# A change to a kernel

A Trainium2 kernel in Tile for eight cores. Each change is traced through the code before it is run; then its result is given, and at the end why.

## The inputs

From the reference program:

~~~python
D_MODEL = 1024
BATCH = 1
SEQ = 2048
DEPTH = 1
HEAD_DIM = 128
DN_HEADS = D_MODEL // 256
DN_WIDTH = DN_HEADS * HEAD_DIM
CONV_WIDTH = 4
CHUNK = 64
SWA_GROUPS = ((128, 1), (512, 4), (2048, 16))
N_GROUPS = 3
SWA_HEADS = D_MODEL // 256
SWA_WIDTH = SWA_HEADS * HEAD_DIM
ROPE_DIM = HEAD_DIM // 4
ROPE_THETA = 500000.0
N_BRANCHES = 2
EPS = 1e-6
NEG_INF = -1e30
IN_SIZES = (3 * DN_WIDTH, DN_WIDTH, DN_HEADS, DN_HEADS,
            N_GROUPS * SWA_WIDTH, N_GROUPS * SWA_WIDTH, N_GROUPS * SWA_WIDTH, SWA_WIDTH,
            N_BRANCHES * D_MODEL)
IN_COLS = sum(IN_SIZES)
kernel_name = "hybrid_gated_deltanet_dilated_swa_block"
_drawn_inputs = setup_float32
def setup_float32(seed: int = 0) -> dict:
    key = jax.random.key(0)
    ks = jax.random.split(key, 13)
    f32 = jnp.float32
    x = jax.random.normal(ks[0], (BATCH, SEQ, D_MODEL), f32)
    norm_w = 1.0 + 0.02 * jax.random.normal(ks[1], (DEPTH, D_MODEL), f32)
    w_in = jax.random.normal(ks[2], (DEPTH, D_MODEL, IN_COLS), f32) * D_MODEL ** -0.5
    conv_w = jax.random.normal(ks[3], (DEPTH, CONV_WIDTH, 1, 3 * DN_WIDTH), f32) * CONV_WIDTH ** -0.5
    dn_a_log = jnp.log(jax.random.uniform(ks[4], (DEPTH, DN_HEADS), f32, 1.0, 16.0))
    dn_dt_bias = 0.1 * jax.random.normal(ks[5], (DEPTH, DN_HEADS), f32)
    dn_norm_w = 1.0 + 0.02 * jax.random.normal(ks[6], (DEPTH, HEAD_DIM), f32)
    q_norm_w = 1.0 + 0.02 * jax.random.normal(ks[7], (DEPTH, N_GROUPS, HEAD_DIM), f32)
    k_norm_w = 1.0 + 0.02 * jax.random.normal(ks[8], (DEPTH, N_GROUPS, HEAD_DIM), f32)
    w_branch_dn = jax.random.normal(ks[9], (DEPTH, DN_WIDTH, D_MODEL), f32) * DN_WIDTH ** -0.5
    w_branch_swa = jax.random.normal(ks[10], (DEPTH, SWA_WIDTH, D_MODEL), f32) * SWA_WIDTH ** -0.5
    w_out = jax.random.normal(ks[11], (DEPTH, D_MODEL, D_MODEL), f32) * D_MODEL ** -0.5
    return {"x": x, "norm_w": norm_w, "w_in": w_in, "conv_w": conv_w, "dn_a_log": dn_a_log,
            "dn_dt_bias": dn_dt_bias, "dn_norm_w": dn_norm_w, "q_norm_w": q_norm_w, "k_norm_w": k_norm_w,
            "w_branch_dn": w_branch_dn, "w_branch_swa": w_branch_swa, "w_out": w_out}
def setup_float32(seed=0):
    import zlib
    import numpy as np
    out = dict(_drawn_inputs(seed))
    spreads = {}
    factors = {'norm_w': 5.165,
     'dn_a_log': 3.44,
     'dn_dt_bias': 8.0,
     'dn_norm_w': 8.0,
     'q_norm_w': 8.0,
     'k_norm_w': 8.0}
    for name, (base, spread) in spreads.items():
        noise = np.random.default_rng([zlib.crc32(name.encode()), seed]).standard_normal(out[name].shape)
        drawn = base * np.exp(spread * noise) if base else spread * noise
        out[name] = __import__('jax').numpy.asarray(drawn.astype(out[name].dtype))
    for name, factor in factors.items():
        out[name] = (out[name] * factor).astype(out[name].dtype)
    return out
def setup_inputs():
    return {k: jnp.asarray(v).astype(jnp.bfloat16) for k, v in setup_float32(0).items()}
~~~

## The kernel

This version passes the check below. Parts that the changes do not touch are left out, as marked.

~~~python
import contextlib
import numpy as np
import ml_dtypes
import concourse.bass as bass
import concourse.tile as tile
from concourse import mybir
from concourse.bass import Dst, RemoteDMATransfer
from concourse.libnrt import PhysicalAddress, get_dma_mask_from_physical
from concourse.libnrt import logical_to_physical_core_id
BF = mybir.dt.bfloat16
F32 = mybir.dt.float32
F16 = mybir.dt.float16
ALU = mybir.AluOpType
AF = mybir.ActivationFunctionType
AX = mybir.AxisListType
GROUPS = [list(range(8))]
NEG = -1e30
SCALE = 128.0 ** -0.5
EPS = 1e-6
C_Q, C_K, C_V, C_Z, C_BA = 0, 512, 1024, 1536, 2048
C_SQ, C_SK, C_SV, C_SZ, C_G = 2056, 3592, 5128, 6664, 7176
def input_shard_spec():
    return {}
# ... lines 24 to 70 left out
def kernel(tc, ins, outs):
# ... lines 72 to 80 left out
    x_in = ins["x"]
    w_in = ins["w_in"][0].rearrange("(k p) c -> p k c", p=128)
    with (
        tc.sbuf_pool(name="const", bufs=1) as cp,
# ... lines 85 to 88 left out
    ):
        def ps(tag, shape=(128, 512), dt=F32, name="ps"):
            return pp.tile(list(shape), dt, tag=tag, name=name, bufs={"pj": 2, "dn": 3, "at": 2, "po": 1}[tag])
        xt = bp.tile([128, 3, 1024], BF, name="xt", tag="xt")
        cb = cp.tile([128, cb_np.shape[1]], BF, name="cb")
        cf = cp.tile([128, cf_np.shape[1]], F32, name="cf")
        pc = cp.tile([128, 97], F32, name="pc")
        pm = cp.tile([128, 256], BF, name="pm")
        rows = cp.tile([63, 128], BF, name="rows")
        idh = cp.tile([128, 128], F16, name="idh")
        w32 = cp.tile([128, 2, 3, 32], BF, name="w32")
        dnp = cp.tile([128, 2, 4], BF, name="dnp")
        xown = x_in[0, bass.ds(pid * 256, 256), :].rearrange("(t p) d -> p t d", p=128)
        nc.sync.dma_start(out=xt[:, 1, :], in_=xown[:, 0])
        nc.scalar.dma_start(out=xt[:, 2, :], in_=xown[:, 1])
        nc.sync.dma_start(out=xt[:, 0, :], in_=x_in[0, bass.ds(((pid + 7) % 8) * 256 + 128, 128), :])
        nc.sync.dma_start(out=idh[:], in_=idh_d[:, :])
        nc.scalar.dma_start(out=cb[:, 0:128], in_=cb_d[:, 0:128])
        nc.sync.dma_start(out=rows[0:8, :], in_=ins["norm_w"][0].rearrange("(k p) -> k p", p=128))
        nc.gpsimd.dma_start(out=rows[8:56, :], in_=ins["conv_w"][0, :, 0, :].rearrange("j (c p) -> (j c) p", p=128))
        nc.gpsimd.dma_start(out=rows[56:57, :], in_=ins["dn_norm_w"][:, :])
        nc.gpsimd.dma_start(out=rows[57:60, :], in_=ins["q_norm_w"][0])
        nc.sync.dma_start(out=rows[60:63, :], in_=ins["k_norm_w"][0])
        nc.sync.dma_start(out=pc[:], in_=pc_d[bass.ds(pid, 1), :, :].rearrange("o p f -> (o p) f"))
        nhalf = cp.tile([128, 16], F32, name="nhalf")
        half = cp.tile([128, 8], F32, name="half")
        nc.gpsimd.memset(nhalf[:], -0.5)
        nc.gpsimd.memset(half[:], 0.5)
        nc.sync.dma_start(out=w32[:, 0], in_=ins["q_norm_w"][0][:, 0:32].partition_broadcast(128))
        nc.sync.dma_start(out=w32[:, 1], in_=ins["k_norm_w"][0][:, 0:32].partition_broadcast(128))
        def late_params():
            nc.sync.dma_start(out=dnp[:, 0], in_=ins["dn_a_log"][0].partition_broadcast(128))
            nc.sync.dma_start(out=dnp[:, 1], in_=ins["dn_dt_bias"][0].partition_broadcast(128))
            nc.sync.dma_start(out=cf[:], in_=cf_d[:, :])
            nc.sync.dma_start(out=cb[:, 128:], in_=cb_d[:, 128:])
            nc.sync.dma_start(out=pm[:], in_=pm_d[bass.ds(pid, 1), :, :].rearrange("o p f -> (o p) f"))
        def CB(k, rows_=128):
            o, n = OB[k]
            return cb[0:rows_, o:o + n]
        def CF(k, rows_=128):
            o, n = OF[k]
            return cf[0:rows_, o:o + n]
        ident = CB("ident")
        def wload(c0, n, eng=None):
            w = wp.tile([128, 8, 512], BF, name="w", tag="w")
            (eng or nc.sync).dma_start(out=w[:, :, 0:n], in_=w_in[:, :, c0:c0 + n])
            return w
        wba = cp.tile([128, 8, 8], BF, name="wba")
        def rstd(dst, ss, scale, eps, n):
            tmp = sp.tile([128, n], F32, name="rs_tmp", tag="rs_tmp%d" % n)
            nc.vector.tensor_scalar(out=tmp[:], in0=ss, scalar1=scale, scalar2=eps, op0=ALU.mult, op1=ALU.add)
            return nc.gpsimd.tensor_tensor(out=dst, in0=tmp[:], in1=nhalf[:, 0:n], op=ALU.pow)
        def after(later, earlier):
            tc.add_manual_dep(later.ins, earlier.ins.name, mybir.DependencyInfo(mybir.DependencyClass.NoSync, mybir.DependencyReason.DATA), reason="issue order")
        pw_ps = ps("at", (128, 64), BF)
        nc.tensor.transpose(pw_ps[:, 0:63], rows[:], ident[0:63, 0:63])
        pw = cp.tile([128, 63], F32, name="pw")
        nc.vector.tensor_copy(out=pw[:], in_=pw_ps[:, 0:63])
        junk = cp.tile([128, 128], BF, name="junk")
        xsq = bp.tile([128, 3072], BF, name="xsq", tag="ao")
        xh = bp.tile([128, 3, 1024], F16, name="xh", tag="gz1")
        xss = cp.tile([128, 3], F32, name="xss")
        xr = cp.tile([128, 3], F32, name="xr")
        for t in (1, 2, 0):
            if t == 2:
                nc.vector.scalar_tensor_tensor(out=xsq[:, t * 1024:(t + 1) * 1024], in0=xt[:, t, :], scalar=1.0, in1=xt[:, t, :], op0=ALU.mult, op1=ALU.mult, accum_out=xss[:, t:t + 1])
            else:
                nc.scalar.activation(out=xsq[:, t * 1024:(t + 1) * 1024], in_=xt[:, t, :], func=AF.Square, accum_out=xss[:, t:t + 1])
        xpow = rstd(xr[:], xss[:], 1.0 / 1024, EPS, 3)
        nc.vector.tensor_tensor(out=xr[:, 0:1], in0=xr[:, 0:1], in1=pc[:, 96:97], op=ALU.mult)
        for t in (1, 2, 0):
            nc.vector.tensor_scalar(out=xh[:, t, :], in0=xt[:, t, :], scalar1=xr[:, t:t + 1], scalar2=None, op0=ALU.mult)
        hT = bp.tile([128, 8, 384], F16, name="hT", tag="hT")
        for k2 in range(4):
            hp = ps("at", (128, 2, 384), F16)
            for t in (1, 2, 0):
                for i in range(2):
                    nc.tensor.transpose(hp[:, i, t * 128:(t + 1) * 128], xh[:, t, (2 * k2 + i) * 128:(2 * k2 + i + 1) * 128], idh[:])
            k = 2 * k2
            nc.scalar.activation(out=hT[:, k, :], in_=hp[:, 0, :], func=AF.Copy, scale=pw[:, k:k + 1])
            nc.vector.tensor_scalar(out=hT[:, k + 1, :], in0=hp[:, 1, :], scalar1=pw[:, k + 1:k + 2], scalar2=None, op0=ALU.mult)
        rtab = bp.tile([128, 2, 3, 3, 2, 32], F16, name="rtab", tag="rt")
        ctab, stab = rtab[:, 0], rtab[:, 1]
        for t in (1, 2, 0):
            for qk in range(2):
# ... lines 174 to 176 left out
                w2 = w32[:, qk, :, 16:32]
                after(nc.gpsimd.tensor_tensor(out=ctab[:, t, :, qk, 0:16], in0=w1, in1=cosb, op=ALU.mult), xpow)
                after(nc.gpsimd.tensor_tensor(out=ctab[:, t, :, qk, 16:32], in0=w2, in1=cosb, op=ALU.mult), xpow)
                after(nc.gpsimd.tensor_tensor(out=stab[:, t, :, qk, 16:32], in0=w1, in1=sinb, op=ALU.mult), xpow)
                nc.vector.scalar_tensor_tensor(out=stab[:, t, :, qk, 0:16], in0=w2, scalar=-1.0, in1=sinb, op0=ALU.mult, op1=ALU.mult)
        weff = cp.tile([128, 3], F32, name="weff")
        nc.vector.tensor_tensor(out=weff[:], in0=pw[:, 57:60], in1=pw[:, 60:63], op=ALU.mult)
        nc.vector.memset(weff[0:32, :], 1.0)
        def own(k, t):
            return hT[:, k, 128 + t * 128:256 + t * 128]
        a2a_in = {1: bp.tile([128, 8, 384], F16, name="a2a_in1", tag="gz1"), 2: bp.tile([128, 8, 384], F16, name="a2a_in2", tag="gz2")}
        ao = bp.tile([128, 8192], F16, name="ao", tag="ao")
        a2a_out = {g: ao[:, (g - 1) * 3072:g * 3072].rearrange("d (r f) -> d r f", r=8) for g in (1, 2)}
        back_in = ao[:, 6144:8192].rearrange("d (r f) -> d r f", r=8)
        qT0 = bp.tile([128, 4, 256], F16, name="qT0")
        kT0 = bp.tile([128, 4, 384], F16, name="kT0")
        v0 = bp.tile([128, 3, 512], F16, name="v0")
        last_proj = [None]
        def qk_tile(g, t, wq, wk):
            qks = (0, 1) if t else (1,)
            raw = sp.tile([128, 2, 4, 128], F16, name="raw", tag="raw", bufs=3)
            ssq = sp.tile([128, 2, 4], F32, name="ssq", tag="ssq")
# ... lines 199 to 208 left out
            ra = sp.tile([128, 2, 4, 32], F32, name="ra", tag="ra", bufs=1)
            rb = sp.tile([128, 2, 4, 32], F32, name="rb", tag="rb", bufs=1)
            rc = sp.tile([128, 2, 4, 32], F32, name="rc", tag="rc", bufs=1)
            def tb(tab, a, b):
                return tab[:, t, g, sl, a:b].unsqueeze(2).broadcast_to([128, n2, 4, b - a])
            nc.gpsimd.tensor_tensor(out=ra[:, sl], in0=raw[:, sl, :, 0:32], in1=tb(ctab, 0, 32), op=ALU.mult)
            nc.gpsimd.tensor_tensor(out=rb[:, sl, :, 0:16], in0=raw[:, sl, :, 16:32], in1=tb(stab, 0, 16), op=ALU.mult)
            nc.gpsimd.tensor_tensor(out=rb[:, sl, :, 16:32], in0=raw[:, sl, :, 0:16], in1=tb(stab, 16, 32), op=ALU.mult)
            nc.gpsimd.tensor_tensor(out=rc[:, sl], in0=ra[:, sl], in1=rb[:, sl], op=ALU.add)
            rq = sp.tile([128, 2, 4], F32, name="rq", tag="rq")
            rstd(rq[:, sl, :].rearrange("p a b -> p (a b)"), ssq[:, sl, :].rearrange("p a b -> p (a b)"), 1.0 / 128, EPS, 4 * n2)
            xn = sp.tile([128, 2, 4, 128], F16, name="xn", tag="xn")
            nc.vector.tensor_tensor(out=xn[:, sl, :, 32:128], in0=raw[:, sl, :, 32:128], in1=rq[:, sl, :].unsqueeze(3).broadcast_to([128, n2, 4, 96]), op=ALU.mult)
            nc.vector.tensor_tensor(out=xn[:, sl, :, 0:32], in0=rc[:, sl], in1=rq[:, sl, :].unsqueeze(3).broadcast_to([128, n2, 4, 32]), op=ALU.mult)
            def transposed():
                tp = ps("at", (128, 2, 4, 128), F16)
                for qk in qks:
                    for h in range(4):
                        after(nc.tensor.transpose(tp[:, qk, h, :], xn[:, qk, h, :], idh[:]), last_proj[0])
                return tp
            return transposed
        def swa():
            for g in (2, 1):
                wq = wload(C_SQ + g * 512, 512)
                wk = wload(C_SK + g * 512, 512)
                wv = wload(C_SV + g * 512, 512)
                buf = a2a_in[g][:].rearrange("d (h p) (s i) -> d s h p i", p=2, s=3)
                def put(t, tp):
                    i0 = 64 * (t - 1)
                    src = tp[:].rearrange("d s h (i p) -> d s h p i", p=2)
                    for h2 in range(2):
                        hsl = slice(h2 * 2, h2 * 2 + 2)
                        nc.scalar.activation(out=buf[:, 0, hsl, :, i0:i0 + 64], in_=src[:, 0, hsl], func=AF.Copy)
                        nc.vector.tensor_scalar(out=buf[:, 1, hsl, :, i0:i0 + 64], in0=src[:, 1, hsl], scalar1=weff[:, g:g + 1], scalar2=None, op0=ALU.mult)
                t1 = qk_tile(g, 1, wq, wk)
                yield
                t2 = qk_tile(g, 2, wq, wk)
                put(1, t1())
                yield
                for hh in range(2):
                    pj = ps("pj", (128, 2, 256))
                    for h2 in range(2):
                        h = hh * 2 + h2
                        for k in range(8):
                            last_proj[0] = nc.tensor.matmul(pj[:, h2, :], lhsT=wv[:, k, h * 128:(h + 1) * 128], rhs=hT[:, k, 128:384], start=(k == 0), stop=(k == 7))
                    nc.vector.tensor_copy(out=buf[:, 2, hh * 2:hh * 2 + 2], in_=pj[:].rearrange("d h (i p) -> d h p i", p=2))
                put(2, t2())
                with tc.collective(replica_groups=GROUPS, stream="s%d" % g, shared_outs=[a2a_out[g]], sems=1) as cc:
                    (recv,) = cc.sems
                    inc = cc.remote_dma_broadcast_einops(a2a_out[g], a2a_in[g][:], remote_sem=recv, rearrange="R P S F -> S P R F")
                    cc.wait_inc(recv, inc, acquire=[a2a_out[g]])
                yield "sent"
            wq = wload(C_SQ, 512)
            wk = wload(C_SK, 512)
            wv = wload(C_SV, 512)
            def put0(t, tp):
                if t:
                    nc.scalar.activation(out=qT0[:, :, (t - 1) * 128:t * 128], in_=tp[:, 0], func=AF.Copy)
                nc.vector.tensor_scalar(out=kT0[:, :, t * 128:(t + 1) * 128], in0=tp[:, 1], scalar1=weff[:, 0:1], scalar2=None, op0=ALU.mult)
            prev = None
            for t in (0, 1, 2):
                pend = qk_tile(0, t, wq, wk)
                if prev:
                    put0(t - 1, prev())
                prev = pend
                yield
            for t in (0, 1, 2):
                pj = ps("pj")
                for k in range(8):
                    last_proj[0] = nc.tensor.matmul(pj[:], lhsT=hT[:, k, t * 128:(t + 1) * 128], rhs=wv[:, k, :], start=(k == 0), stop=(k == 7))
                nc.scalar.activation(out=v0[:, t, :], in_=pj[:], func=AF.Copy)
                if t == 1:
                    put0(2, prev())
                yield
        fill = swa()
        sent = 0
        while sent < 2:
            sent += next(fill) == "sent"
            if sent == 0 and late_params:
                nc.sync.dma_start(out=wba[:], in_=w_in[:, :, C_BA:C_BA + 8])
                late_params()
                late_params = None
        ba_ps = ps("at", (128, 2, 8))
        for t in range(2):
            for k in range(8):
                nc.tensor.matmul(ba_ps[:, t, :], lhsT=own(k, t), rhs=wba[:, k, :], start=(k == 0), stop=(k == 7))
        sc = cp
        ba = sc.tile([128, 2, 8], F32, name="ba")
        nc.vector.tensor_copy(out=ba[:], in_=ba_ps[:])
        th = sc.tile([128, 2, 4], F32, name="th")
        nc.scalar.activation(out=th[:], in_=ba[:, :, 0:4], func=AF.Tanh, scale=0.5)
        beta = sc.tile([128, 8], F32, name="beta")
        nc.vector.tensor_scalar(out=beta[:], in0=th[:].rearrange("p a b -> p (a b)"), scalar1=0.5, scalar2=0.5, op0=ALU.mult, op1=ALU.add)
        sb = sc.tile([128, 8], F32, name="sb")
        nc.gpsimd.tensor_tensor(out=sb[:], in0=beta[:], in1=half[:], op=ALU.pow)
        ea = sc.tile([128, 4], F32, name="ea")
        nc.scalar.activation(out=ea[:], in_=dnp[:, 0, :], func=AF.Exp)
        av = sc.tile([128, 2, 4], F32, name="av")
        nc.vector.tensor_tensor(out=av[:], in0=ba[:, :, 4:8], in1=dnp[:, 1:2, :].broadcast_to([128, 2, 4]), op=ALU.add)
        an = sc.tile([128, 2, 4], F32, name="an")
        nc.vector.scalar_tensor_tensor(out=an[:], in0=av[:], scalar=-1.0, in1=av[:], op0=ALU.mult, op1=ALU.min)
        ex = sc.tile([128, 2, 4], F32, name="ex")
        nc.scalar.activation(out=ex[:], in_=an[:], func=AF.Exp)
        ln = sc.tile([128, 2, 4], F32, name="ln")
        nc.scalar.activation(out=ln[:], in_=ex[:], func=AF.Ln, bias=1.0)
        spl = sc.tile([128, 2, 4], F32, name="spl")
        nc.vector.scalar_tensor_tensor(out=spl[:], in0=av[:], scalar=0.0, in1=ln[:], op0=ALU.max, op1=ALU.add)
        g0_ = sc.tile([128, 2, 4], F32, name="g0_")
        nc.vector.tensor_tensor(out=g0_[:], in0=spl[:], in1=ea[:].unsqueeze(1).broadcast_to([128, 2, 4]), op=ALU.mult)
        gg = sc.tile([128, 2, 4], F32, name="gg")
        nc.vector.tensor_scalar(out=gg[:], in0=g0_[:], scalar1=-1.0, scalar2=-110.0, op0=ALU.mult, op1=ALU.max)
        with tc.sbuf_pool(name="dnw", bufs=2) as db, contextlib.ExitStack() as stack:
            dp = stack.enter_context(tc.sbuf_pool(name="dna", bufs=2))
            lp1 = stack.enter_context(tc.sbuf_pool(name="late1", bufs=1))
            lp = stack.enter_context(tc.sbuf_pool(name="late", bufs=2))
            diag = bp.tile([128, 48, 128], BF, name="diag", tag="g16")
            for j in range(48):
                if j % 3 == 0:
                    nc.scalar.activation(out=diag[:, j, :], in_=ident, func=AF.Copy, scale=pw[:, 8 + j:9 + j])
                else:
                    (nc.gpsimd if j % 3 == 1 else nc.vector).tensor_scalar(out=diag[:, j, :], in0=ident, scalar1=pw[:, 8 + j:9 + j], scalar2=0.0, op0=ALU.mult, op1=ALU.add)
            rawT = dp.tile([128, 12, 259], BF, name="rawT", bufs=1)
            for s in range(3):
                w = wload(s * 512, 512)
                for c in range(4):
                    pj = ps("pj")
                    for k in range(8):
                        nc.tensor.matmul(pj[:, 0:259], lhsT=w[:, k, c * 128:(c + 1) * 128], rhs=hT[:, k, 125:384], start=(k == 0), stop=(k == 7))
                    if c % 2:
                        nc.scalar.activation(out=rawT[:, s * 4 + c, :], in_=pj[:, 0:259], func=AF.Copy)
                    else:
                        nc.vector.tensor_copy(out=rawT[:, s * 4 + c, :], in_=pj[:, 0:259])
            st_dn = [None, None]
            def dn_chunk(t):
                hs = slice(t * 4, t * 4 + 4)
                tg = dp.tile([128, 4, 128], F32, name="tg", tag="f5", bufs=2)
# ... lines 345 to 350 left out
                gc = dp.tile([128, 4], F32, name="gc", tag="gc")
                nc.vector.tensor_copy(out=gc[:], in_=gcp[:])
                ngc = dp.tile([128, 4], F32, name="ngc", tag="ngc")
                nc.vector.tensor_scalar(out=ngc[:], in0=gc[:], scalar1=-1.0, scalar2=None, op0=ALU.mult)
                dg = dp.tile([128, 4], F32, name="dg", tag="dg")
                nc.vector.tensor_tensor(out=dg[:], in0=gr[:, :, 127], in1=gc[:], op=ALU.subtract)
                egc = dp.tile([128, 4], F32, name="egc", tag="egc")
                edg = dp.tile([128, 4], F32, name="edg", tag="edg")
                egl = bp.tile([128, 4], F32, name="egl%d" % t)
# ... lines 360 to 362 left out
                egr = dp.tile([128, 4, 128], BF, name="egr", tag="egr", bufs=1)
                nc.scalar.activation(out=egr[:], in_=gr[:], func=AF.Exp)
                dta = dp.tile([128, 4, 128], F32, name="dta", tag="f5", bufs=2)
                nc.vector.tensor_tensor(out=dta[:], in0=gr[:], in1=CB("ltm").unsqueeze(1).broadcast_to([128, 4, 128]), op=ALU.add)
                DT = dp.tile([128, 4, 128], BF, name="DT", tag="DT", bufs=1)
                for h in range(4):
# ... lines 369 to 371 left out
                for s in range(3):
                    cps = ps("dn")
                    for c in range(4):
                        for j in range(4):
                            nc.tensor.matmul(cps[:, c * 128:(c + 1) * 128], lhsT=rawT[:, s * 4 + c, t * 128 + j:t * 128 + j + 128],
                                             rhs=diag[:, j * 12 + s * 4 + c, :], start=(j == 0), stop=(j == 3))
                    tt = dp.tile([128, 512], F32, name="tt", tag="f5", bufs=2)
                    nc.scalar.activation(out=tt[:], in_=cps[:], func=AF.Tanh, scale=0.5)
                    y = dp.tile([128, 4, 128], BF, name="y", tag="y%d" % s, bufs=1)
                    nc.vector.scalar_tensor_tensor(out=y[:].rearrange("p a b -> p (a b)"), in0=tt[:], scalar=1.0, in1=cps[:], op0=ALU.add, op1=ALU.mult)
                    y2.append(y)
                    yield
                ss = dp.tile([128, 2, 4], F32, name="ssd", tag="ssd")
                for s in range(2):
                    sq = dp.tile([128, 4, 128], BF, name="sq", tag="b5")
                    nc.vector.tensor_tensor(out=sq[:], in0=y2[s][:], in1=y2[s][:], op=ALU.mult)
                    nc.vector.tensor_reduce(out=ss[:, s, :], in_=sq[:], axis=AX.X, op=ALU.add)
                rr = dp.tile([128, 8], F32, name="rr", tag="rr")
                rstd(rr[:], ss[:].rearrange("p a b -> p (a b)"), 1.0, 4 * EPS, 8)
                rk = dp.tile([128, 4], F32, name="rk", tag="rk")
                nc.vector.tensor_tensor(out=rk[:], in0=rr[:, 4:8], in1=sb[:, hs], op=ALU.mult)
                qh = dp.tile([128, 4, 128], BF, name="qh", tag="qh", bufs=1)
                kt = dp.tile([128, 4, 128], BF, name="kt", tag="kt", bufs=1)
                vk = db.tile([128, 4, 2, 128], BF, name="vk", tag="vk", bufs=2)
                kd = bp.tile([128, 4, 128], BF, name="kd%d" % t)
# ... lines 397 to 404 left out
                for h in range(4):
                    nc.tensor.transpose(tp[:, h, 0, :], kt[:, h, :], ident)
                    nc.tensor.transpose(tp[:, h, 1, :], qh[:, h, :], ident)
                kqT = dp.tile([128, 4, 2, 128], BF, name="kqT", tag="kqT", bufs=1)
                nc.scalar.activation(out=kqT[:], in_=tp[:], func=AF.Copy)
                qgT = bp.tile([128, 4, 128], BF, name="qgT%d" % t)
                nc.vector.tensor_tensor(out=qgT[:], in0=kqT[:, :, 1, :], in1=egr[:], op=ALU.mult)
                yield
                LT = dp.tile([128, 4, 128], BF, name="LT", tag="LT", bufs=1)
                AT = bp.tile([128, 4, 128], BF, name="AT%d" % t)
# ... lines 415 to 425 left out
                L = db.tile([128, 4, 128], BF, name="L", tag="L")
                nc.scalar.activation(out=L[:], in_=lp[:], func=AF.Copy)
                def bc(k):
                    return CB(k).unsqueeze(1).broadcast_to([128, 4, 128])
                nL = {}
                def make_nl(s):
                    nL[s] = db.tile([128, 4, 128], BF, name="nL", tag="nL%d" % t, bufs=2)
                    nc.gpsimd.tensor_tensor(out=nL[s][:], in0=L[:], in1=bc("nm%d" % s), op=ALU.mult)
                T = db.tile([128, 4, 128], BF, name="T", tag="T%d" % t, bufs=2)
                TT = db.tile([128, 4, 128], BF, name="TT", tag="TT%d" % t, bufs=2)
                t0 = dp.tile([128, 4, 128], BF, name="t0", tag="b5")
                nc.vector.tensor_tensor(out=t0[:], in0=L[:], in1=bc("nm1"), op=ALU.mult)
                nc.vector.tensor_tensor(out=T[:], in0=t0[:], in1=bc("ident"), op=ALU.add)
                t1 = dp.tile([128, 4, 128], BF, name="t1", tag="b5")
                nc.vector.tensor_tensor(out=t1[:], in0=LT[:], in1=bc("nmT1"), op=ALU.mult)
                nc.vector.tensor_tensor(out=TT[:], in0=t1[:], in1=bc("ident"), op=ALU.add)
                yield "init"
                for s in (2, 4, 8, 16, 32, 64):
# ... lines 444 to 448 left out
                    Z = db.tile([128, 4, 128], BF, name="Z", tag="Z", bufs=2)
# ... lines 450 to 453 left out
                    TTn = db.tile([128, 4, 128], BF, name="TT", tag="TT%d" % t, bufs=2)
                    nc.vector.tensor_tensor(out=TTn[:], in0=tp1[:], in1=TT[:], op=ALU.add)
                    if s != 64:
# ... lines 457 to 459 left out
                        Tn = db.tile([128, 4, 128], BF, name="T", tag="T%d" % t, bufs=2)
                        nc.vector.tensor_tensor(out=Tn[:], in0=tp2[:], in1=T[:], op=ALU.add)
                        T = Tn
                    TT = TTn
                yield
                uw = bp.tile([128, 4, 2, 128], BF, name="uw%d" % t)
# ... lines 466 to 474 left out
                wT = bp.tile([128, 4, 128], BF, name="wT%d" % t)
                nc.vector.tensor_copy(out=wT[:], in_=wtp[:])
                st_dn[t] = dict(uw=uw, wT=wT, kd=kd, qgT=qgT, AT=AT, egl=egl)
            def attend(tiles, mst, lst, store):
                n = len(tiles)
                sm = lp.tile([128, 2, 256], F32, name="sm", tag="sm")
                mx = lp.tile([128, 4], F32, name="mx", tag="mx")
# ... lines 482 to 488 left out
                nm = lp.tile([128, 4], F32, name="nm", tag="nm")
                nc.vector.tensor_scalar(out=nm[:, 0:n], in0=mx[:, 0:n], scalar1=-SCALE, scalar2=None, op0=ALU.mult)
                yield
                P = lp.tile([128, 2, 256], F16, name="P", tag="P")
                for i, (q, kk, nk, mask, vs) in enumerate(tiles):
                    nc.scalar.activation(out=P[:, i, 0:nk], in_=sm[:, i, 0:nk], func=AF.Exp, scale=SCALE, bias=nm[:, i:i + 1], accum_out=lst[:, i:i + 1])
                rl = lp.tile([128, 4], F32, name="rl", tag="rl")
# ... lines 496 to 499 left out
                PT = lp.tile([128, 2, 2, 128], F16, name="PT", tag="PT")
# ... lines 501 to 517 left out
            O0T = bp.tile([128, 4, 256], F16, name="O0T")
            st0 = bp.tile([128, 2, 2, 4], F32, name="st0")
            back_out = lp1.tile([128, 8, 256], F16, name="back_out")
            st1 = bp.tile([128, 4, 2, 2], F32, name="st1")
            st2 = bp.tile([128, 2, 8], F32, name="st2")
            own_mask = CB("mask")[:, 128:256]
            def local(blk, h0):
                tiles = []
                for h in (h0, h0 + 1):
                    tiles.append((qT0[:, h, blk * 128:(blk + 1) * 128], kT0[:, h, blk * 128:blk * 128 + 256], 256,
                                  pm[:] if blk == 0 else CB("mask"),
                                  [v0[:, blk, h * 128:(h + 1) * 128], v0[:, blk + 1, h * 128:(h + 1) * 128]]))
                yield from attend(tiles, st0[:, blk, 0, h0:h0 + 2], st0[:, blk, 1, h0:h0 + 2],
                                  lambda o: nc.vector.tensor_copy(out=O0T[:, h0:h0 + 2, blk * 128:(blk + 1) * 128], in_=o[:]))
            qv = bp.tile([128, 3, 1024], F16, name="qv", tag="xt")
            def prep(g):
                nb = 8 if g == 2 else 2
                Qc = qv[:, 0 if g == 2 else 2]
                vc = lp.tile([128, 1024], F16, name="vc", tag="vc", bufs=1)
                for eng, dst, off in ((nc.vector, Qc, 0), (nc.gpsimd, vc[:], 256)):
                    eng.tensor_copy(out=dst.rearrange("d (u r j) -> d u r j", u=nb, r=8),
                                    in_=a2a_out[g][:, :, off:off + 128].rearrange("d r (j u) -> d u r j", u=nb))
                vps = ps("at", (128, 8, 128), F16)
                V = lp1.tile([128, 8, 128], F16, name="V1") if g == 1 else qv[:, 1].rearrange("d (u f) -> d u f", u=8)
# ... lines 542 to 546 left out
            def wide(Qc, V, u0):
                rec = a2a_out[2]
                us = (u0, u0 + 1)
                tiles = [(Qc[:, u * 128:(u + 1) * 128], rec[:, :, 128 + u:256:8], 128, own_mask, [V[:, u, :]]) for u in us]
                def store(o):
                    bview = back_in[:, :, 128:256].rearrange("d r (j u) -> d u r j", u=8)
                    for i, u in enumerate(us):
                        (nc.vector.tensor_copy if i % 2 else nc.scalar.copy)(out=bview[:, u], in_=o[:, i, :].rearrange("d (r j) -> d r j", j=16))
                yield from attend(tiles, st2[:, 0, u0:u0 + 2], st2[:, 1, u0:u0 + 2], store)
            def mid(Qc, V, n2, b):
                rec = a2a_out[1]
                tiles = []
                for n in (2 * n2, 2 * n2 + 1):
                    q = Qc[:, b * 512 + n * 128:b * 512 + (n + 1) * 128]
                    if n == 0:
                        tiles.append((q, rec[:, 0:2, 128 + b:256:2], 128, own_mask, [V[:, 4 * b, :]]))
                    else:
                        tiles.append((q, rec[:, 2 * n - 2:2 * n + 2, 128 + b:256:2], 256, CB("mask"), [V[:, 4 * b + n - 1, :], V[:, 4 * b + n, :]]))
                yield from attend(tiles, st1[:, 2 * n2:2 * n2 + 2, 0, b], st1[:, 2 * n2:2 * n2 + 2, 1, b],
                                  lambda o: nc.vector.tensor_copy(out=back_in[:, 4 * n2:4 * n2 + 4, b:128:2].rearrange("d (n r) m -> d n r m", n=2), in_=o[:, 0:2, :].rearrange("d n (r m) -> d n r m", r=2)))
            def together(gens, width=2):
                gens = list(gens)
                while gens:
                    for g_ in gens[:width]:
                        if next(g_, "end") == "end":
                            gens.remove(g_)
                    yield
            r1 = bp.tile([8, 4, 64], F32, name="r1")
            r2 = bp.tile([8, 16, 16], F32, name="r2")
            def attention():
                Q2, V2 = prep(2)
                yield
                yield from together([wide(Q2, V2, u0) for u0 in (0, 2, 4, 6)])
                Q1, V1 = prep(1)
                yield
                yield from together([mid(Q1, V1, n2, b) for n2 in range(2) for b in range(2)])
                s1p = ps("at", (4, 4, 128))
                for n in range(4):
                    nc.tensor.transpose(s1p[:, n, :], st1[:, n, :, :].rearrange("q a b -> q (a b)"), CF("identf"))
                s2p = ps("at", (16, 128))
                nc.tensor.transpose(s2p[:], st2[:].rearrange("q a b -> q (a b)"), CF("identf"))
                s1r = lp.tile([4, 512], F32, name="s1r", tag="sm")
                s2r = lp.tile([16, 128], F32, name="s2r", tag="P")
                nc.vector.tensor_copy(out=s1r[:], in_=s1p[:].rearrange("k n q -> k (n q)"))
                nc.vector.tensor_copy(out=s2r[:], in_=s2p[:])
                with tc.collective(replica_groups=GROUPS, stream="back", shared_outs=[back_out[:], r1[:], r2[:]], sems=1) as cc:
                    (recv,) = cc.sems
                    inc = cc.remote_dma_broadcast_einops(r1[:], s1r[:], remote_sem=recv, rearrange="Z k (S m) -> S Z k m")
                    inc += cc.remote_dma_broadcast_einops(r2[:], s2r[:], remote_sem=recv, rearrange="Z k (S m) -> S Z k m")
                    inc += cc.remote_dma_broadcast_einops(back_out[:], back_in[:], remote_sem=recv, rearrange="R P S F -> S P R F")
                    cc.wait_inc(recv, inc, acquire=[back_out[:], r1[:], r2[:]])
                yield
                for _ in fill:
                    pass
                yield from together([local(blk, h0) for blk in range(2) for h0 in (0, 2)])
            att = attention()
            d0_, d1_ = dn_chunk(0), dn_chunk(1)
            while next(d0_) != "init":
                next(att, None)
                next(fill, None)
            while next(d1_) != "init":
                next(d0_, None)
                next(att, None)
                next(fill, None)
            for d_ in (d0_, d1_):
                for _ in d_:
                    next(att, None)
                    next(fill, None)
            send = bp.tile([128, 2, 4, 128], BF, name="send")
            d0, d1 = st_dn
            B1 = db.tile([128, 4, 128], BF, name="B1", tag="TT0", bufs=2)
            M1 = db.tile([128, 4, 128], BF, name="M1", tag="T0", bufs=2)
            M2T = db.tile([128, 4, 128], BF, name="M2T", tag="T1", bufs=2)
            B2 = db.tile([128, 4, 128], BF, name="B2", tag="TT1", bufs=2)
            for hh in range(2):
                bm = ps("dn", (128, 2, 2, 128))
                for h2 in range(2):
# ... lines 624 to 626 left out
                for h2 in range(2):
                    h = hh * 2 + h2
                    nc.vector.scalar_tensor_tensor(out=M1[:, h, :], in0=ident, scalar=d0["egl"][:, h:h + 1], in1=bm[:, h2, 1, :], op0=ALU.mult, op1=ALU.subtract)
            b2p = ps("dn", (128, 4, 128))
            m2p = ps("dn", (128, 4, 128))
# ... lines 632 to 636 left out
            for h in range(4):
                nc.vector.scalar_tensor_tensor(out=M2T[:, h, :], in0=ident, scalar=d1["egl"][:, h:h + 1], in1=m2p[:, h, :], op0=ALU.mult, op1=ALU.subtract)
            mcp = ps("dn", (128, 4, 128))
            for h in range(4):
                nc.tensor.matmul(mcp[:, h, :], lhsT=M1[:, h, :], rhs=M2T[:, h, :], start=True, stop=True)
            nc.scalar.activation(out=send[:, 0], in_=mcp[:], func=AF.Copy)
            bcp = ps("dn", (128, 4, 128))
            for h in range(4):
                nc.tensor.matmul(bcp[:, h, :], lhsT=M2T[:, h, :], rhs=B1[:, h, :], start=True, stop=True)
            nc.vector.tensor_tensor(out=send[:, 1], in0=bcp[:], in1=B2[:], op=ALU.add)
            gath = bp.tile([128, 8, 1024], BF, name="gath", tag="g16")
            with tc.collective(replica_groups=GROUPS, stream="s0", shared_outs=[gath[:]], sems=1) as cc:
                (recv,) = cc.sems
                inc = cc.remote_dma_broadcast_einops(gath[:], send[:].rearrange("p a h d -> p (a h d)"), remote_sem=recv, repeat="R p f -> S p R f")
                cc.wait_inc(recv, inc, acquire=[gath[:]])
            gz2 = bp.tile([128, 3072], BF, name="gz2", tag="gz2")
            gz1 = bp.tile([128, 3072], BF, name="gz1", tag="gz1")
            szT = gz2[:, 1024:3072].rearrange("p (a b c) -> p a b c", a=2, b=4)
            gTa, gTb = gz1[:].rearrange("p (a b c) -> p a b c", b=2, c=256), gz2[:, 0:1024].rearrange("p (a b c) -> p a b c", b=2, c=256)
            def zgates():
                for zi, c0 in enumerate((C_Z, C_SZ)):
                    w = wload(c0, 512)
                    for hh in range(2):
                        pj = ps("pj", (128, 2, 256))
                        for h2 in range(2):
                            h = hh * 2 + h2
                            for k in range(8):
                                nc.tensor.matmul(pj[:, h2, :], lhsT=w[:, k, h * 128:(h + 1) * 128], rhs=hT[:, k, 128:384], start=(k == 0), stop=(k == 7))
                        zt = sp.tile([128, 2, 256], F32, name="zt", tag="raw", bufs=3)
                        nc.scalar.activation(out=zt[:], in_=pj[:], func=AF.Tanh, scale=0.5)
                        nc.vector.scalar_tensor_tensor(out=szT[:, zi, hh * 2:hh * 2 + 2, :], in0=zt[:], scalar=1.0, in1=pj[:], op0=ALU.add, op1=ALU.mult)
                        yield
                for gi in range(4):
                    w = wload(C_G + gi * 512, 512)
                    br, base = gi // 2, (gi % 2) * 4
                    for hh in range(2):
                        pj = ps("pj", (128, 2, 256))
                        for h2 in range(2):
                            h = hh * 2 + h2
                            for k in range(8):
                                nc.tensor.matmul(pj[:, h2, :], lhsT=w[:, k, h * 128:(h + 1) * 128], rhs=hT[:, k, 128:384], start=(k == 0), stop=(k == 7))
                        zt = sp.tile([128, 2, 256], F32, name="zt", tag="raw", bufs=3)
                        nc.scalar.activation(out=zt[:], in_=pj[:], func=AF.Tanh, scale=0.5)
                        c0_ = base + hh * 2
                        nc.gpsimd.tensor_scalar(out=gTa[:, c0_:c0_ + 2, br, :] if c0_ < 6 else gTb[:, 0:2, br, :], in0=zt[:], scalar1=0.5, scalar2=0.5, op0=ALU.mult, op1=ALU.add)
                        yield
            odnT = bp.tile([128, 4, 256], BF, name="odnT")
            def dn_out():
                nc.vector.memset(gath[:, 7, 512:1024], 0.0)
                for c in range(1, 7):
                    sps = ps("dn")
                    for h in range(4):
                        nc.tensor.matmul(sps[:, h * 128:(h + 1) * 128], lhsT=gath[:, c, h * 128:(h + 1) * 128], rhs=gath[:, c - 1, 512 + h * 128:640 + h * 128], start=True, stop=True)
                    nc.vector.tensor_tensor(out=gath[:, c, 512:1024], in0=sps[:], in1=gath[:, c, 512:1024], op=ALU.add)
                    yield
                S = db.tile([128, 4, 128], BF, name="S", tag="T0")
                nc.vector.tensor_copy(out=S[:].rearrange("p a b -> p (a b)"), in_=gath[:].rearrange("p c f -> p (c f)")[:, bass.ds(((pid + 7) % 8) * 1024 + 512, 512)])
                whalf = cp.tile([128, 1], F32, name="whalf")
                nc.vector.tensor_scalar(out=whalf[:], in0=pw[:, 56:57], scalar1=0.5, scalar2=None, op0=ALU.mult)
                for t in range(2):
                    d = st_dn[t]
                    vp = ps("dn", (128, 4, 128))
                    for h in range(4):
                        nc.tensor.matmul(vp[:, h, :], lhsT=d["wT"][:, h, :], rhs=S[:, h, :], start=True, stop=True)
                    vn = db.tile([128, 4, 128], BF, name="vn", tag="T1")
                    nc.vector.tensor_tensor(out=vn[:], in0=d["uw"][:, :, 0, :], in1=vp[:], op=ALU.subtract)
                    op = ps("dn", (128, 4, 128))
                    for h in range(4):
                        nc.tensor.matmul(op[:, h, :], lhsT=d["qgT"][:, h, :], rhs=S[:, h, :], start=True, stop=False)
                        nc.tensor.matmul(op[:, h, :], lhsT=d["AT"][:, h, :], rhs=vn[:, h, :], start=False, stop=True)
                    if t == 0:
                        s2 = ps("dn", (128, 4, 128))
                        for h in range(4):
                            nc.tensor.matmul(s2[:, h, :], lhsT=d["kd"][:, h, :], rhs=vn[:, h, :], start=True, stop=True)
                        Sn = db.tile([128, 4, 128], BF, name="S", tag="T0")
                        for h in range(4):
                            nc.vector.scalar_tensor_tensor(out=Sn[:, h, :], in0=S[:, h, :], scalar=d["egl"][:, h:h + 1], in1=s2[:, h, :], op0=ALU.mult, op1=ALU.add)
                        S = Sn
                    yield
                    osb = sp.tile([128, 4, 128], F32, name="osb", tag="raw", bufs=3)
                    nc.scalar.activation(out=osb[:], in_=op[:], func=AF.Copy)
                    oss = lp.tile([128, 4], F32, name="oss", tag="oss")
                    for h in range(4):
                        nc.scalar.activation(out=junk[:], in_=osb[:, h, :], func=AF.Square, accum_out=oss[:, h:h + 1])
                    orr = lp.tile([128, 4], F32, name="orr", tag="orr")
                    rstd(orr[:], oss[:], 1.0 / 128, EPS, 4)
                    on = db.tile([128, 4, 128], BF, name="on", tag="TT0")
                    for h in range(4):
                        nc.vector.tensor_scalar(out=on[:, h, :], in0=osb[:, h, :], scalar1=orr[:, h:h + 1], scalar2=None, op0=ALU.mult)
                    otp = ps("dn", (128, 4, 128), BF)
                    for h in range(4):
                        nc.tensor.transpose(otp[:, h, :], on[:, h, :], ident)
                    nc.vector.scalar_tensor_tensor(out=odnT[:, :, t * 128:(t + 1) * 128], in0=otp[:], scalar=whalf[:], in1=szT[:, 0, :, t * 128:(t + 1) * 128], op0=ALU.mult, op1=ALU.mult)
            zg, dno = zgates(), dn_out()
            for _ in dno:
                next(att, None)
                next(zg, None)
            for _ in att:
                next(zg, None)
            l0 = lp.tile([128, 2, 2, 8], F32, name="l0", tag="l0", bufs=1)
            for blk in range(2):
                nc.vector.tensor_tensor(out=l0[:, blk].rearrange("q a (h p) -> q a h p", p=2), in0=st0[:, blk].unsqueeze(3).broadcast_to([128, 2, 4, 2]),
                                        in1=CF("par").unsqueeze(1).unsqueeze(1).broadcast_to([128, 2, 4, 2]), op=ALU.mult)
            m0p = ps("at", (8, 2, 128))
            for ml in range(2):
                for blk in range(2):
                    nc.tensor.matmul(m0p[:, ml, blk * 64:(blk + 1) * 64], lhsT=l0[:, blk, ml, :], rhs=CF("pair"), start=True, stop=True)
            stt = [lp.tile([8, 3, 128], F32, name="stt%d" % ml, tag="sm") for ml in range(2)]
# ... lines 745 to 751 left out
            mm = lp.tile([8, 128], F32, name="mm", tag="mm", bufs=1)
            nc.vector.tensor_tensor(out=mm[:], in0=stt[0][:, 0, :], in1=stt[0][:, 1, :], op=ALU.max)
            nc.vector.tensor_tensor(out=mm[:], in0=mm[:], in1=stt[0][:, 2, :], op=ALU.max)
            df = db.tile([8, 3, 128], F32, name="df", tag="vk", bufs=2)
            nc.vector.tensor_tensor(out=df[:], in0=stt[0][:], in1=mm[:].unsqueeze(1).broadcast_to([8, 3, 128]), op=ALU.subtract)
            ee = db.tile([8, 3, 128], F32, name="ee", tag="vk", bufs=2)
            nc.scalar.activation(out=ee[:], in_=df[:], func=AF.Exp)
            nc.vector.tensor_tensor(out=ee[:], in0=ee[:], in1=stt[1][:], op=ALU.mult)
            nc.vector.tensor_tensor(out=mm[:], in0=ee[:, 0], in1=ee[:, 1], op=ALU.add)
            nc.vector.tensor_tensor(out=mm[:], in0=mm[:], in1=ee[:, 2], op=ALU.add)
            nc.vector.reciprocal(out=mm[:], in_=mm[:])
            al = db.tile([8, 3, 128], BF, name="al", tag="L", bufs=2)
            nc.vector.tensor_tensor(out=al[:], in0=ee[:], in1=mm[:].unsqueeze(1).broadcast_to([8, 3, 128]), op=ALU.mult)
            osw = bp.tile([128, 4, 256], BF, name="osw")
            for hp in range(8):
# ... lines 767 to 769 left out
                ma = db.tile([128, 3, 128], BF, name="ma", tag="Z")
                nc.vector.tensor_tensor(out=ma[:, 0], in0=ap_[:, 0], in1=O0T[:, h, p:256:2], op=ALU.mult)
                nc.vector.tensor_tensor(out=ma[:, 1:3], in0=ap_[:, 1:3], in1=back_out[:, hp, :].rearrange("d (g i) -> d g i", g=2), op=ALU.mult)
                mb = db.tile([128, 128], BF, name="mb", tag="nL0")
                nc.gpsimd.tensor_tensor(out=mb[:], in0=ma[:, 0], in1=ma[:, 1], op=ALU.add)
                nc.gpsimd.tensor_tensor(out=mb[:], in0=mb[:], in1=ma[:, 2], op=ALU.add)
                nc.vector.tensor_tensor(out=osw[:, h, p:256:2], in0=mb[:], in1=szT[:, 1, h, p:256:2], op=ALU.mult)
            for _ in zg:
                pass
            wbd = wp.tile([128, 4, 1024], BF, name="wbd", tag="w")
            nc.sync.dma_start(out=wbd[:], in_=ins["w_branch_dn"][0].rearrange("(k p) c -> p k c", p=128))
            wbs = wp.tile([128, 4, 1024], BF, name="wbs", tag="w")
            nc.sync.dma_start(out=wbs[:], in_=ins["w_branch_swa"][0].rearrange("(k p) c -> p k c", p=128))
            wo = []
            for half in range(2):
                w = wp.tile([128, 8, 512], BF, name="wo", tag="w")
                nc.sync.dma_start(out=w[:], in_=ins["w_out"][0].rearrange("(k p) c -> p k c", p=128)[:, :, half * 512:(half + 1) * 512])
                wo.append(w)
            xres = bp.tile([128, 3, 1024], BF, name="xres", tag="xt")
            nc.sync.dma_start(out=xres[:, 0:2, :], in_=xown)
            mT = bp.tile([128, 8, 256], BF, name="mT", tag="hT")
            fin = bp.tile([128, 2, 1024], BF, name="fin", tag="rt")
            ov = out[0].rearrange("(r t p) f -> p r t f", p=128, t=2)
            for t in range(2):
                fing = bp.tile([128, 8, 1024], BF, name="fing", tag="g16") if t else bp.tile([128, 8, 1024], BF, name="fing0", tag="ao")
                tt = slice(t * 128, (t + 1) * 128)
                for c in range(0, 8, 2):
# ... lines 797 to 801 left out
                    yg = db.tile([128, 2, 2, 128], BF, name="yg", tag="TT1")
                    nc.vector.tensor_tensor(out=yg[:], in0=yp[:], in1=gTa[:, c:c + 2, :, tt] if c < 6 else gTb[:, :, :, tt], op=ALU.mult)
                    nc.vector.tensor_tensor(out=mT[:, c:c + 2, tt], in0=yg[:, :, 0], in1=yg[:, :, 1], op=ALU.add)
                for half in range(2):
                    op = ps("pj")
                    for k in range(8):
                        nc.tensor.matmul(op[:], lhsT=mT[:, k, t * 128:(t + 1) * 128], rhs=wo[half][:, k, :], start=(k == 0), stop=(k == 7))
                    nc.vector.tensor_tensor(out=fin[:, t, half * 512:(half + 1) * 512], in0=op[:], in1=xres[:, t, half * 512:(half + 1) * 512], op=ALU.add)
                with tc.collective(replica_groups=GROUPS, stream="fin%d" % t, shared_outs=[fing[:]], sems=1) as cc:
                    (recv,) = cc.sems
                    for arm in tc.SwitchCoreId([mybir.EngineType.Pool, mybir.EngineType.SP, mybir.EngineType.Activation], n=128):
# ... lines 813 to 820 left out
                        if me == 0:
                            cc.wait_inc(recv, 64, acquire=[fing[:]])
                            for r in range(8):
                                (nc.sync if r % 2 else nc.scalar).dma_start(out=ov[:, r, t], in_=fing[:, r])
~~~

## The check

Each version is built for the chip and then run in the instruction-level simulator with its race detector on. The run must end, and the outputs must be finite and agree with the reference within bounds. A version can fail by a data race, a semaphore race, a deadlock, NaN or inf, wrong values, a read of memory that it has not written, or a refusal by the build. The simulator fills memory that was never written with NaN and refuses most reads of bytes that still belong to an earlier tile. Tile gives a tile its slot at its first write; tiles of one tag take their slots in the order in which the code first writes them, while other ready work may be reordered; a deadlock over slots is found when the kernel is built.

## Change 1, to the kernel above

~~~diff
--- before.py
+++ after.py
@@ -158,6 +158,12 @@
         nc.vector.tensor_tensor(out=xr[:, 0:1], in0=xr[:, 0:1], in1=pc[:, 96:97], op=ALU.mult)
         for t in (1, 2, 0):
             nc.vector.tensor_scalar(out=xh[:, t, :], in0=xt[:, t, :], scalar1=xr[:, t:t + 1], scalar2=None, op0=ALU.mult)
+        dn_w = []
+        for s in range(3):
+            dn_w.append(wload(s * 512, 512))
+            if s == 0:
+                nc.sync.dma_start(out=wba[:], in_=w_in[:, :, C_BA:C_BA + 8])
+                late_params()
         hT = bp.tile([128, 8, 384], F16, name="hT", tag="hT")
         for k2 in range(4):
             hp = ps("at", (128, 2, 384), F16)
@@ -281,13 +287,6 @@
                     put0(2, prev())
                 yield
         fill = swa()
-        sent = 0
-        while sent < 2:
-            sent += next(fill) == "sent"
-            if sent == 0 and late_params:
-                nc.sync.dma_start(out=wba[:], in_=w_in[:, :, C_BA:C_BA + 8])
-                late_params()
-                late_params = None
         ba_ps = ps("at", (128, 2, 8))
         for t in range(2):
             for k in range(8):
@@ -323,13 +322,13 @@
             lp = stack.enter_context(tc.sbuf_pool(name="late", bufs=2))
             diag = bp.tile([128, 48, 128], BF, name="diag", tag="g16")
             for j in range(48):
-                if j % 3 == 0:
+                if j % 4 == 0:
                     nc.scalar.activation(out=diag[:, j, :], in_=ident, func=AF.Copy, scale=pw[:, 8 + j:9 + j])
                 else:
-                    (nc.gpsimd if j % 3 == 1 else nc.vector).tensor_scalar(out=diag[:, j, :], in0=ident, scalar1=pw[:, 8 + j:9 + j], scalar2=0.0, op0=ALU.mult, op1=ALU.add)
+                    (nc.gpsimd if j % 4 == 1 else nc.vector).tensor_scalar(out=diag[:, j, :], in0=ident, scalar1=pw[:, 8 + j:9 + j], scalar2=0.0, op0=ALU.mult, op1=ALU.add)
             rawT = dp.tile([128, 12, 259], BF, name="rawT", bufs=1)
             for s in range(3):
-                w = wload(s * 512, 512)
+                w = dn_w[s]
                 for c in range(4):
                     pj = ps("pj")
                     for k in range(8):
@@ -600,18 +599,14 @@
                     pass
                 yield from together([local(blk, h0) for blk in range(2) for h0 in (0, 2)])
             att = attention()
-            d0_, d1_ = dn_chunk(0), dn_chunk(1)
-            while next(d0_) != "init":
-                next(att, None)
-                next(fill, None)
-            while next(d1_) != "init":
-                next(d0_, None)
-                next(att, None)
-                next(fill, None)
-            for d_ in (d0_, d1_):
-                for _ in d_:
-                    next(att, None)
-                    next(fill, None)
+            chains = [dn_chunk(0), dn_chunk(1)]
+            for c_ in chains:
+                while next(c_) != "init":
+                    pass
+            while chains:
+                for c_ in list(chains):
+                    if next(c_, "end") == "end":
+                        chains.remove(c_)
             send = bp.tile([128, 2, 4, 128], BF, name="send")
             d0, d1 = st_dn
             B1 = db.tile([128, 4, 128], BF, name="B1", tag="TT0", bufs=2)
@@ -649,6 +644,9 @@
                 (recv,) = cc.sems
                 inc = cc.remote_dma_broadcast_einops(gath[:], send[:].rearrange("p a h d -> p (a h d)"), remote_sem=recv, repeat="R p f -> S p R f")
                 cc.wait_inc(recv, inc, acquire=[gath[:]])
+            sent = 0
+            while sent < 2:
+                sent += next(fill) == "sent"
             gz2 = bp.tile([128, 3072], BF, name="gz2", tag="gz2")
             gz1 = bp.tile([128, 3072], BF, name="gz1", tag="gz1")
             szT = gz2[:, 1024:3072].rearrange("p (a b c) -> p a b c", a=2, b=4)
@@ -728,11 +726,12 @@
                         nc.tensor.transpose(otp[:, h, :], on[:, h, :], ident)
                     nc.vector.scalar_tensor_tensor(out=odnT[:, :, t * 128:(t + 1) * 128], in0=otp[:], scalar=whalf[:], in1=szT[:, 0, :, t * 128:(t + 1) * 128], op0=ALU.mult, op1=ALU.mult)
             zg, dno = zgates(), dn_out()
+            next(zg)
+            next(zg)
             for _ in dno:
                 next(att, None)
-                next(zg, None)
             for _ in att:
-                next(zg, None)
+                pass
             l0 = lp.tile([128, 2, 2, 8], F32, name="l0", tag="l0", bufs=1)
             for blk in range(2):
                 nc.vector.tensor_tensor(out=l0[:, blk].rearrange("q a (h p) -> q a h p", p=2), in0=st0[:, blk].unsqueeze(3).broadcast_to([128, 2, 4, 2]),
~~~

### Trace

1. The diff, hunk by hunk.
   - Hunk 1: after the `xh` writes, three `wload(s * 512, 512)` calls fill three slots of tag `w`. The `wba` DMA and `late_params()` (into `dnp`, `cf`, `cb[:, 128:]`, `pm`) move here.
   - Hunk 2: removes the loop that ran `swa()` for groups 2 and 1 before `ba_ps`, along with the old `wba`/`late_params` calls.
   - Hunk 3: the engine split of `diag` (tag `g16`) uses `j % 4`; the DeltaNet projections take `dn_w[s]`.
   - Hunk 4: the two `dn_chunk` generators reach "init" one after the other, then alternate, with no `att` or `fill` between.
   - Hunk 5: the "sent" loop now follows the `s0` collective on `gath`, before the `gz2` and `gz1` tiles.
   - Hunk 6: `next(zg)` runs twice before the `dno` loop; `next(zg, None)` leaves both the `dno` and the `att` loops.

2. Hunk 1, slots. How many `w` slots exist is left out. The tail writes `wbd`, `wbs` and two `wo` tiles, all needed across `for t in range(2)`, so the passing code likely has at least four. Sizes agree: 8 x 512 x 2 = 8192 bytes and 4 x 1024 x 2 = 8192 bytes. `dn_w` holds three until the rawT matmuls. The next `wload` in code order is `wq` of group 2, now after `gath`, so no earlier-written tile waits for a later one.

3. Hunk 1, names and readers. `late_params` and `wba` are defined above this point, and `late_params` is no longer rebound. `wba` is read by `ba_ps`, `dnp` by `ea` and `av`, `cf` and `cb[:, 128:]` by the DeltaNet constants: all later in code order, with the DMA writes tracked by tile. The early transpose of `rows` reads `ident`, the first 128 columns, which have their own earlier DMA. Nothing is lost.

4. Hunk 2: does `ba_ps` need anything from `swa`? It reads `hT` through `own(k, t)` and `wba`, both written. `last_proj[0]` is still used only inside `swa` and `qk_tile`, whose relative order is unchanged; the lines in `qk_tile` that might set it are left out.

5. Hunk 3. The j values 0 to 47 are all still covered: j = 0 on ScalarE, j = 1 on GpSimd, j = 2 and 3 on VectorE, and so on to j = 47 on VectorE (47 % 4 = 3). Operands are SBUF (`ident`, `pw`), legal for all three engines. `dn_w[0..2]` holds columns 0, 512 and 1024, the same as `s * 512`.

6. Hunk 4, tags. Chunk 0 writes `LT`, `kt`, `kqT` (bufs=1) before "init", and the printed post-init lines use `L` (2 slots), `nL%d`, `T%d`, `TT%d` (per chunk, 2 slots), `Z` (2 slots) and `vk` (2 slots). Two chunks alive together need two `L` and two `vk`: these fit. Does `dn` with three PSUM slots suffice while the two alternate? The allocations and yields inside the s-loop are partly left out, so this cannot be decided; the printed lines show no shortage. `st_dn` is filled for both chunks before `d0, d1 = st_dn`.

7. Hunk 5. `gath` takes `g16` after `diag`, whose last readers are the conv matmuls of both chunks, now complete in code order. Then the loop runs group 2 and group 1: `a2a_in[2]` writes tag `gz2`, `a2a_in[1]` writes tag `gz1` (after `xh`), and both are sent before "sent" is yielded. The `gz2` and `gz1` gate tiles are written only later. `attention` begins after both sends, so `prep(2)` has its `a2a_out[2]`.

8. Hunk 6, trips of `zgates`. It yields after each `hh`. First next: zi = 0, `c0 = C_Z`, hh = 0, writing `szT[:, 0, 0:2, :]`. Second next: zi = 0, hh = 1, writing `szT[:, 0, 2:4, :]`. It stops there. The third next would begin zi = 1 (`C_SZ`) and write `szT[:, 1, 0:2, :]`; the fourth writes `szT[:, 1, 2:4, :]`. Eight more trips write the gates, twelve in all.

9. Does `dn_out` get its half? It reads `szT[:, 0, :, t * 128:(t + 1) * 128]`, all four heads, both written by the two calls. That suspicion closes on `next(zg)` twice.

10. Who reads `szT[:, 1]`, and when? In the `hp` loop: `nc.vector.tensor_tensor(out=osw[:, h, p:256:2], in0=mb[:], in1=szT[:, 1, h, p:256:2], op=ALU.mult)`. The next advance of `zg` in printed code is `for _ in zg: pass`, which stands after that loop. Before the change, the `dno` loop (six yields for c = 1..6, two for t) called `next(zg, None)` eight times, passing trip four, and the `att` loop went further. Now the `dno` loop calls only `next(att, None)` and the `att` loop holds `pass`. `zg` is not passed to `attention`.

11. What is in those bytes at the read? `szT = gz2[:, 1024:3072]` in [2, 4, 256], so `szT[:, 1]` is columns 2048 to 3071 of `gz2`, bytes 4096 to 6143 per partition. The tile took its slot at the first write, `szT[:, 0, 0:2]`. The same slot held `a2a_in2`, 8 x 384 x 2 = 6144 bytes, fully written for the send. So hp = 0 reads bytes last written for `a2a_in2`, never by `gz2`. The read has no earlier write in its tile to depend on, and the later `zgates` writes can only be ordered behind it. Scheduling therefore cannot repair it. All eight hp trips have the same fault.

12. Could a left-out line advance `zg`? Lines 745 to 751 lie at the `stt` setup, 767 to 769 before `ma`. The latter must at least define `h`, `p` and `ap_`; the passing code had already run `zg` past trip four by then, so nothing printed calls for an advance there.

13. The rest of hunk 6. `gTa` and `gTb` are read only after `for _ in zg: pass`. After the two early `zt`, the `raw` tag (3 slots) carries `osb`, then `raw` of group 0 and the other `zt`, with no holder waiting on a later writer seen. `fill` is drained inside `attention` before its `local` calls, so `qT0`, `kT0` and `v0` exist.

14. Weighing. The read of `szT[:, 1]` ahead of its only writer is fixed by trace order and holds on every schedule. The bytes still belong to the earlier `a2a_in2`, and the simulator refuses such a read, so stale finite values are unlikely to reach the output check. The alternated chunks over `dn` are the only other open place, and no printed line shows a cycle. The expectation is a stop at the first `osw` product.

Verdict before the run: it reads memory that it has not written, or goes out of bounds (chance of passing: 4 in 100).

### Result

The version read memory that it had not written, or went out of bounds.

~~~text
concourse.bass_interp.WorkerFailure: Worker process crashed during simulation: 1 (exit code 1), 2 (exit code 1), 3 (exit code 1), 4 (exit code 1), 5 (exit code 1), 6 (exit code 1), 8 (exit code 1)
Worker 1 raised RuntimeError: Attempt to read data for sbuf tensor gz2_1476 (id: 223) accessed memory that's potentially conflicting with
- a2a_in2_240 (line 193, id: 32)
(The other workers' errors are in this exception's `raised`, and on stderr.)
~~~

## Trying a fix

Steps 10 and 11 found this fault: worker 1's refused read in `gz2_1476` (id 223) is that of `szT[:, 1]`, whose bytes still belong to `a2a_in2_240` (line 193, id 32). Trips three and four of `zgates` must precede the `osw` loop; after `att` they stay late.

~~~diff
--- before.py
+++ after.py
@@ -733,4 +733,6 @@
             for _ in att:
                 pass
+            next(zg)
+            next(zg)
             l0 = lp.tile([128, 2, 2, 8], F32, name="l0", tag="l0", bufs=1)
             for blk in range(2):
~~~

Trips three and four write all four heads of `szT[:, 1]` before the first `osw` product; the gate halves are still drained before `yg`. Each trip finishes its own `pj` and `raw` tiles, and the one added early `w` tile follows group 0's loads, so no slot cycle shows. What remains is a second fault behind the stopped read, in the merge or the final loop, whose slot orders are otherwise those of the passing kernel. Chance of passing: 88 in 100.

The patched version passed the check.

The run confirms that the two advances cure the fault in the simulator; the patched version was not run on a chip. No order beyond the need is added. The change's deferral is kept for the eight gate trips, while the `C_SZ` half moves ahead of the merge, which the read requires. The calls could also stand before the `dno` loop, where `zgates()` already runs twice; that place was not tried here.

## Why change 1 failed

The deciding rule rests on the order of the code, and the message shows its effect: a read traced before its only writer gets no dependency on it. Before the change, the eight `dno` yields took `zg` past trip four, so both halves of `szT` were written ahead of the `osw` product. A chip would be harmed: it would multiply by stale float16 query, key and value bytes read as bfloat16 (not run).

The trace in hindsight. The verdict before the run was right. Steps 10 and 11 decided it: the advances of `zg` were counted against the reader of `szT[:, 1]`, and the slot's earlier holder was named as in the message.

Step 12 is an inference about left-out lines; the result confirms that none of them advanced `zg` in time. Steps 2 and 6 rested on left-out lines: the slot count of tag `w` and the `dn` allocations of two alternating chunks. The patched version keeps both arrangements and differs only by the two added calls, so neither stops it in the build or the simulator. Step 6 also credits the printed lines after "init" with `L`, `nL%d` and `vk`; those tiles are printed only before it, and their uses after it are left out, which changes nothing in the verdict. Step 14's open place is settled the same way.

To carry over. When advances of a generator are removed or moved, count its remaining trips before each reader of what it writes; a drain loop after the reader does not help.
